# A change to a kernel

A Trainium2 kernel in Tile. Each change is traced through the code before it is run; then its result is given, and at the end why.

## The inputs

From the reference program:

~~~python
D_MODEL = 2048
BATCH = 1
SEQ = 256
DEPTH = 1
N_BRANCH = 4
BRANCH_WIDTH = 512
EPS = 1e-6
N_MOD = 6
DA_HEADS = 4
DA_QK_DIM = 64
DA_V_DIM = 128
Q_BLOCK = 128
N_BUCKETS = 32
MAX_DISTANCE = 128
ML_HEADS = 4
ML_DIM = 128
ML_CONV = 4
GLA_HEADS = 4
GLA_DK = 64
GLA_DV = 128
GLA_RANK = 16
GLA_TAU = 16.0
CHUNK = 64
S5_CH = 16
S5_GROUPS = BRANCH_WIDTH // S5_CH
S5_STATE = 64
FFN_HIDDEN = -(-(8 * D_MODEL) // (3 * 256)) * 256
DA_QK_W = DA_HEADS * 2 * DA_QK_DIM
DA_V_W = DA_HEADS * DA_V_DIM
ML_W = ML_HEADS * ML_DIM
GLA_K_W = GLA_HEADS * GLA_DK
GLA_V_W = GLA_HEADS * GLA_DV
IN_SPLITS = (DA_QK_W, DA_QK_W, DA_V_W,
             ML_W, ML_W, ML_W, ML_W, ML_HEADS, ML_HEADS,
             GLA_K_W, GLA_K_W, GLA_V_W, GLA_V_W, GLA_RANK,
             BRANCH_WIDTH)
IN_WIDTH = sum(IN_SPLITS)
kernel_name = 'hybrid_gated_parallel_mixer_trunk'
~~~

The reference program's inputs, by name, type and shape:

~~~text
x: float32 [1, 256, 2048]
c: float32 [1, 2048]
ada_w: float32 [1, 2048, 12288]
ada_b: float32 [1, 12288]
norm_g: float32 [1, 4, 2048]
w_in: float32 [1, 2048, 5656]
rel_bias: float32 [32, 4]
diff_lambda: float32 [1, 4, 64]
ml_conv: float32 [1, 4, 1024]
ml_gate_b: float32 [1, 2, 4]
gla_wa2: float32 [1, 16, 256]
gla_ba: float32 [1, 256]
s5_a_re: float32 [1, 32, 64]
s5_a_im: float32 [1, 32, 64]
s5_log_dt: float32 [1, 32]
s5_b_re: float32 [1, 32, 64, 16]
s5_b_im: float32 [1, 32, 64, 16]
s5_c_re: float32 [1, 32, 16, 64]
s5_c_im: float32 [1, 32, 16, 64]
s5_d: float32 [1, 32, 16]
s5_glu_w: float32 [1, 512, 512]
s5_glu_b: float32 [1, 512]
w_branch: float32 [1, 4, 512, 2048]
w_gate: float32 [1, 4, 2048, 2048]
b_gate: float32 [1, 4, 2048]
w_out: float32 [1, 2048, 2048]
ffn_w_in: float32 [1, 2048, 11264]
ffn_w_out: float32 [1, 5632, 2048]
~~~

## The kernel

This version passes the check below.

~~~python
import math
from contextlib import ExitStack
import numpy as np
import concourse.bass as bass
import concourse.tile as tile
from concourse import mybir
from concourse._compat import with_exitstack
F32 = mybir.dt.float32
F32R = mybir.dt.float32r
I32 = mybir.dt.int32
AF = mybir.ActivationFunctionType
ALU = mybir.AluOpType
AX = mybir.AxisListType
PSUM = bass.MemoryType.PSUM
DRAM = bass.MemoryType.DRAM
P = 128
SEQ = 256
D = 2048
NK = D // P
HID = 5632
NJ = HID // P
EPS = 1e-6
LAM_INIT = 0.8 - 0.6 * math.exp(-0.3 * 0)
ROUNDS = (4, 4, 4, 4)
CH = 1024
NB = 4
NR = 3
NF4 = 15
NA = 4
NPRE = 1
AR = (0.5, 0.5, 0.5, 0.5)
AB = 1
NATIVE = ()
S5R = (0.67, 0.67, 0.67, 0.67)
NLEAD = 4
GROUPS = ("gl_r", "gl_v", "da_q", "da_k", "da_v", "s5_u", "ml_q", "ml_k", "ml_v", "ml_o", "gl_qk")
TOKEN_MAJOR = ("da_v", "ml_v", "ml_o", "gl_v", "gl_r")
NEG = -1.0e30
MAGIC = 12582912.0
TWO_PI = 2.0 * math.pi
PI_LO = 3.1415925
VP = {}
_o = 0
for _n, _w in (("ada_b", 96), ("norm_g", 64), ("b_gate", 64), ("glu_b", 4), ("s5_d", 4), ("gla_ba", 2),
               ("conv", 32), ("a_re", 16), ("a_im", 16), ("log_dt", 16), ("ml_gb", 2)):
    VP[_n] = (_o, _o + _w)
    _o += _w
VPW = _o
@with_exitstack
def trunk(ctx: ExitStack, tc: tile.TileContext, A: dict, out: bass.AP, dbg=None):
    nc = tc.nc
    ve, se, te, sy = nc.vector, nc.scalar, nc.tensor, nc.sync
    def tt(o, a, b, op):
        return ve.tensor_tensor(out=o, in0=a, in1=b, op=op)
    def ts(o, a, s1, s2, op0, op1=None):
        if op1 is None:
            return ve.tensor_scalar(out=o, in0=a, scalar1=s1, scalar2=None, op0=op0)
        return ve.tensor_scalar(out=o, in0=a, scalar1=s1, scalar2=s2, op0=op0, op1=op1)
    def stt(o, a, s, b, op0, op1, accum=None):
        return ve.scalar_tensor_tensor(out=o, in0=a, scalar=s, in1=b, op0=op0, op1=op1, accum_out=accum)
    def act(o, i, f, bias=None, scale=None, accum=None):
        kw = {}
        if bias is not None:
            kw["bias"] = bias
        if scale is not None:
            kw["scale"] = scale
        if accum is not None:
            kw["accum_out"] = accum
        return se.activation(out=o, in_=i, func=f, **kw)
    def mm(o, l, r, start, stop):
        return te.matmul(o, lhsT=l, rhs=r, start=start, stop=stop, skip_group_check=True)
    def tap(name, ap):
        if dbg is not None and name in dbg:
            sy.dma_start(dbg[name], ap)
    MUL, ADD, SUB, MAX, MIN = ALU.mult, ALU.add, ALU.subtract, ALU.max, ALU.min
    cp = ctx.enter_context(tc.tile_pool(name="cp", bufs=1))
    ring = ctx.enter_context(tc.tile_pool(name="ring", bufs=1))
    hxp = ctx.enter_context(tc.tile_pool(name="hxp", bufs=NK))
    pmm = ctx.enter_context(tc.tile_pool(name="pmm", bufs=4, space=PSUM))
    pmx = ctx.enter_context(tc.tile_pool(name="pmx", bufs=2, space=PSUM))
    ps5 = ctx.enter_context(tc.tile_pool(name="ps5", bufs=1, space=PSUM))
    def mmtile():
        return pmm.tile([P, 512], F32, name="mmt", tag="mmt")
    def mxtile():
        return pmx.tile([P, 512], F32, name="mxt", tag="mxt")
    early = [None]
    def load(src, ada=False):
        if ada and early[0] is not None:
            raw = early[0].tile([P, 2048], F32, name="raw0", tag="raw0", bufs=NA)
        else:
            raw = ring.tile([P, 2048], F32, name="raw", tag="raw", bufs=NR)
        w = src.shape[-1]
        sy.dma_start(raw[:, :w], src)
        return raw[:, :w]
    def split(raw, pool=None, nb=NB):
        pool = pool or ring
        parts = []
        for h in range(0, raw.shape[-1], CH):
            s = raw[:, h : min(h + CH, raw.shape[-1])]
            n = s.shape[-1]
            hi = pool.tile([P, CH], F32R, name="whi", tag="whi", bufs=nb)
            lo = pool.tile([P, CH], F32R, name="wlo", tag="wlo", bufs=nb)
            se.copy(hi[:, :n], s)
            tt(lo[:, :n], s, hi[:, :n].bitcast(F32), SUB)
            parts.append((hi, lo))
        def get(off, width):
            hi, lo = parts[off // CH]
            o = off % CH
            return hi[:, o : o + width], lo[:, o : o + width]
        return get
    def weights(src, pool=None, nb=NB):
        return split(load(src), pool, nb)
    cb = cp.tile([P, D], F32, name="cb")
    vp = cp.tile([P, VPW], F32, name="vp")
    ones = cp.tile([P, P], F32, name="ones")
    ve.memset(ones, 1.0)
    epst = cp.tile([P, 1], F32, name="epst")
    ve.memset(epst, EPS)
    def V(name):
        a, b = VP[name]
        return vp[:, a:b]
    mixers = ExitStack()
    f4 = mixers.enter_context(tc.tile_pool(name="f4", bufs=NF4))
    first = ExitStack()
    fp = first.enter_context(tc.tile_pool(name="fp", bufs=1))
    early[0] = fp
    def f4t(name):
        return f4.tile([P, 4, 256], F32, name=name, tag="f4")
    for q in range(2):
        t = f4t("crow").rearrange("p a b -> p (a b)")
        sy.dma_start(t[0:1, :], A["c_row"][:, q * 1024 : q * 1024 + 1024])
        for b in range(2):
            ps = mmtile()
            mm(ps, ones[0:1, :], t[0:1, b * 512 : b * 512 + 512], True, True)
            c = q * 1024 + b * 512
            act(cb[:, c : c + 512], ps, AF.Silu)
    ada = cp.tile([P, 96], F32, name="ada")
    def ada_tile(v, j):
        raw = load(A["ada"][v, j], ada=True)
        col = ada[:, v * 16 + j : v * 16 + j + 1]
        stt(raw, raw, 1.0, cb, MUL, MUL, accum=col)
        if v > 1 and j == 15:
            tt(ada[:, v * 16 : v * 16 + 16], ada[:, v * 16 : v * 16 + 16], vp[:, v * 16 : v * 16 + 16], ADD)
    for j in range(NPRE):
        ada_tile(0, j)
        ada_tile(1, j)
    sy.dma_start(vp, A["vp"])
    xq = []
    for q in range(4):
        t = f4t(f"xT{q}")
        sy.dma_start(t, A["xT"][:, 4 * q : 4 * q + 4, :])
        xq.append(t)
    pss = mxtile()
    for q in range(4):
        sq = f4t("sq")
        act(sq, xq[q], AF.Square)
        for k in range(4):
            mm(pss[:, :256], ones, sq[:, k, :], q == 0 and k == 0, q == 3 and k == 3)
    rb = fp.tile([P, 256], F32, name="rb")
    act(rb, pss[:, :256], AF.Sqrt, bias=epst, scale=1.0 / D)
    ve.reciprocal(out=rb, in_=rb)
    amul = cp.tile([P, 32], F32, name="amul")
    hx = []
    def chunks():
        for j in range(NK):
            for v in range(2):
                if j >= NPRE:
                    ada_tile(v, j)
                    yield
            x = xq[j // 4][:, j % 4, :]
            tt(ada[:, j : 32 : 16], ada[:, j : 32 : 16], vp[:, j : 32 : 16], ADD)
            t = hxp.tile([P, 512], F32R, name="hx", tag="hx")
            a = amul[:, j : j + 1]
            stt(a, ada[:, 16 + j : 17 + j], 1.0, vp[:, 96 + j : 97 + j], ADD, MUL)
            stt(x, x, a, rb, MUL, MUL)
            act(x, x, AF.Identity, bias=ada[:, j : j + 1])
            se.copy(t[:, 0:256], x)
            tt(t[:, 256:512], x, t[:, 0:256].bitcast(F32), SUB)
            hx.append(t)
            yield
    chunk_steps = chunks()
    def mm3(o, whl, xhl, start, stop):
        wh, wl = whl
        mm(o, wh, xhl[:, 0:256], start, False)
        mm(o, wh, xhl[:, 256:512], False, False)
        mm(o, wl, xhl[:, 0:256], False, stop)
    def mm3t(o, whl, xhl, tok, start, stop):
        wh, wl = whl
        xh = xhl[:, tok * P : tok * P + P]
        xl = xhl[:, 256 + tok * P : 256 + tok * P + P]
        mm(o, xh, wh, start, False)
        mm(o, xh, wl, False, False)
        mm(o, xl, wh, False, stop)
    proj = {}
    held = {"gl_r": [mxtile(), mxtile()],
            "gl_v": [ps5.tile([P, 512], F32, name="hs0", tag="ys"), ps5.tile([P, 512], F32, name="hs1", tag="bu")]}
    small = cp.tile([P, 256], F32, name="small")
    def group_mm(gname, banks, get, ks, f, l):
        for b in range(2):
            if gname in TOKEN_MAJOR:
                for i, (o, k) in enumerate(ks):
                    mm3t(banks[b], get(o * 512, 512), hx[k], b, f and i == 0, l and i == len(ks) - 1)
            else:
                for n in range(2):
                    for i, (o, k) in enumerate(ks):
                        mm3(banks[b][:, n * 256 : n * 256 + 256], get(o * 512 + (2 * b + n) * P, P),
                            hx[k], f and n == 0 and i == 0, l and i == len(ks) - 1)
    def group_out(gname, banks, first):
        if first:
            proj[gname] = f4t(gname)
        flat = proj[gname].rearrange("p a b -> p (a b)")
        for b in range(2):
            dst = flat[:, b * 512 : b * 512 + 512]
            if first:
                se.copy(dst, banks[b])
            else:
                tt(dst, banks[b], dst, ADD)
    def need(j):
        while len(hx) <= j:
            next(chunk_steps)
    k0 = 0
    for r, kr in enumerate(ROUNDS):
        last = r == len(ROUNDS) - 1
        ahead = 0 if last else 3 * ROUNDS[r + 1]
        rest = GROUPS
        if r == 0:
            lead, rest = GROUPS[:NLEAD], GROUPS[NLEAD:]
            lb = {g: held[g] if g in held else [mmtile(), mmtile()] for g in lead}
            for ka in range(0, kr, 2):
                kb = min(ka + 2, kr)
                need(kb - 1)
                for g, gname in enumerate(lead):
                    get = weights(A["w_in0"][g][:, ka * 512 : kb * 512])
                    group_mm(gname, lb[gname], get, [(k - ka, k) for k in range(ka, kb)], ka == 0, kb == kr)
            for gname in lead:
                if gname not in held:
                    group_out(gname, lb[gname], True)
        need(k0 + kr - 1)
        for i, gname in enumerate(rest):
            g = GROUPS.index(gname)
            gets = [weights(A[f"w_in{r}"][g][:, c : min(c + 2048, kr * 512)]) for c in range(0, kr * 512, 2048)]
            def get(off, width):
                return gets[off // 2048](off % 2048, width)
            keep = gname in held
            banks = held[gname] if keep else [mmtile(), mmtile()]
            group_mm(gname, banks, get, [(k, k0 + k) for k in range(kr)], r == 0 or not keep, True)
            if not keep or last:
                group_out(gname, banks, r == 0 or keep)
            for _ in range(ahead * (i + 1) // len(rest) - ahead * i // len(rest)):
                next(chunk_steps)
        get = weights(A[f"w_sm{r}"])
        bank = mmtile()
        for k in range(kr):
            mm3(bank[:, :256], get(k * P, P), hx[k0 + k], k == 0, k == kr - 1)
        if r == 0:
            se.copy(small, bank[:, :256])
        else:
            tt(small, bank[:, :256], small, ADD)
        k0 += kr
    for n in GROUPS:
        tap(n, proj[n])
    tap("small", small)
    tap("ada", ada)
    first.close()
    early[0] = None
    mt = mixers.enter_context(tc.tile_pool(name="mt", bufs=2, reuse_waits="tile"))
    def A1(shape, name):
        return mt.tile(shape, F32, name=name, tag="A1", bufs=6)
    def A2(shape, name):
        return mt.tile(shape, F32, name=name, tag="A2", bufs=5)
    ident = cp.tile([P, P], F32, name="ident")
    sy.dma_start(ident, A["ident"])
    tri = mt.tile([P, P], F32, name="tri", tag="tri", bufs=1)
    sy.dma_start(tri, A["tri"])
    biasT = f4t("biasT")
    nlam = mt.tile([P, 1], F32, name="nlam", tag="nlam", bufs=1)
    dpool = mixers.enter_context(tc.tile_pool(name="dpool", bufs=1, space=DRAM))
    otag = {}
    def otile(i, h):
        t = mt.tile([P, 256], F32, name=f"o{i}{h}", tag="o", bufs=8)
        otag[i, h] = t
        return t
    def put_o(i, src):
        for h in range(4):
            ps = mxtile()
            for tb in range(2):
                te.transpose(ps[:, tb * P : tb * P + P], src[:, tb, h * P : h * P + P], ident)
            se.copy(otile(i, h), ps[:, 0:256])
            yield
    def rms_scale(ss, n, c):
        act(ss, ss, AF.Sqrt, bias=epst[: ss.shape[0]], scale=1.0 / n)
        ve.reciprocal(out=ss, in_=ss)
        if c != 1.0:
            ts(ss, ss, c, None, MUL)
    def mixer_da():
        oh = A2([33, 384], "oh")
        sy.dma_start(oh, A["onehot"])
        rl = mt.tile([33, 4], F32, name="rl", tag="rl", bufs=1)
        sy.dma_start(rl, A["relb"])
        flip = A1([P, P], "flip")
        sy.dma_start(flip, A["flip"])
        dl = A1([P, 256], "dl")
        sy.dma_start(dl, A["dlam"].broadcast_to([P, 256]))
        ps = mxtile()
        mm(ps[:4, :384], rl, oh, True, True)
        srow = A2([4, 384], "srow")
        se.copy(srow, ps[:4, :384])
        sd = dpool.tile([4, 384], F32, name="sd")
        sy.dma_start(sd, srow)
        hank = f4t("hank")
        src = bass.AP(tensor=sd.tensor, offset=sd.offset, ap=[[1, P], [384, 4], [1, 256]])
        sy.dma_start(hank, src)
        yield
        for hp in range(2):
            ps = mxtile()
            for n in range(2):
                mm(ps[:, n * 256 : n * 256 + 256], flip, hank[:, 2 * hp + n, :], n == 0, True)
            se.copy(biasT[:, 2 * hp : 2 * hp + 2, :].rearrange("p a b -> p (a b)"), ps)
        dv = dl.rearrange("p (a b d) -> p a b d", a=2, b=2)
        pr = A1([P, 2, 64], "pr")
        tt(pr, dv[:, :, 0, :], dv[:, :, 1, :], MUL)
        d2 = mt.tile([P, 2], F32, name="d2", tag="d2", bufs=1)
        ve.tensor_reduce(out=d2, in_=pr, axis=AX.X, op=ADD)
        act(d2, d2, AF.Exp)
        tt(nlam, d2[:, 1:2], d2[:, 0:1], SUB)
        ts(nlam, nlam, LAM_INIT, None, SUB)
        tap("biasT", biasT)
        yield
        q, k, v = proj["da_q"], proj["da_k"], proj["da_v"].rearrange("p a b -> p (a b)").rearrange(
            "p (t f) -> p t f", t=2)
        ob = f4t("oda").rearrange("p a b -> p (a b)").rearrange("p (t f) -> p t f", t=2)
        ss = mt.tile([P, 8], F32, name="ssa", tag="ssa", bufs=1)
        for h in range(4):
            L = [A2([P, 384], "lg") for _ in range(2)]
            st = mt.tile([P, 12], F32, name="st", tag="st")
            for m in range(2):
                ps = mxtile()
                pr = slice(m * 64, m * 64 + 64)
                mm(ps[:, 0:P], q[pr, h, 0:P], k[pr, h, 0:P], True, True)
                mm(ps[:, P:384], q[pr, h, P:256], k[pr, h, :], False, True)
                stt(L[m][:, 0:P], ps[:, 0:P], 0.125, biasT[:, h, P:256], MUL, ADD)
                stt(L[m][:, P:384], ps[:, P:384], 0.125, biasT[:, h, :], MUL, ADD)
            yield
            for tb, js in ((0, slice(0, P)), (1, slice(P, 384))):
                for m in range(2):
                    c = 2 * tb + m
                    ve.tensor_reduce(out=st[:, c : c + 1], in_=L[m][:, js], axis=AX.X, op=MAX, negate=True)
                    act(L[m][:, js], L[m][:, js], AF.Exp, bias=st[:, c : c + 1], accum=st[:, 4 + c : 5 + c])
            ve.reciprocal(out=st[:, 8:12], in_=st[:, 4:8])
            ts(st[:, 9:12:2], st[:, 9:12:2], nlam, None, MUL)
            yield
            for tb in range(2):
                J = P * (tb + 1)
                js = slice(0, P) if tb == 0 else slice(P, 384)
                c = 8 + 2 * tb
                ts(L[0][:, js], L[0][:, js], st[:, c : c + 1], None, MUL)
                stt(L[0][:, js], L[1][:, js], st[:, c + 1 : c + 2], L[0][:, js], MUL, ADD)
                pt = mxtile()
                for jb in range(tb + 1):
                    te.transpose(pt[:, jb * P : jb * P + P], L[0][:, (tb + jb) * P : (tb + jb) * P + P], ident)
                pT = A1([P, 256], "pT")
                se.copy(pT[:, :J], pt[:, :J])
                yield
                po = mxtile()
                for jb in range(tb + 1):
                    mm(po[:, :P], pT[:, jb * P : jb * P + P], v[:, jb, h * P : h * P + P], jb == 0, jb == tb)
                o = ob[:, tb, h * P : h * P + P]
                se.copy(o, po[:, :P])
                junk = A1([P, P], "jk")
                act(junk, o, AF.Square, accum=ss[:, tb * 4 + h : tb * 4 + h + 1])
            yield
        rms_scale(ss, P, 1.0 - LAM_INIT)
        o8 = ob.rearrange("p t (h e) -> p (t h) e", h=4)
        tt(o8, o8, ss.unsqueeze(2).broadcast_to([P, 8, P]), MUL)
        tap("o_a", ob)
        yield
        yield from put_o(0, ob)
    def log_sigmoid(z, e):
        act(e, z, AF.Abs)
        act(e, e, AF.Exp, scale=-1.0)
        act(e, e, AF.Ln, bias=1.0)
        stt(z, z, 0.0, e, MIN, SUB)
    def mixer_ml():
        sel = A2([4, 4, P], "sel")
        sy.dma_start(sel, A["sel"])
        qc, kc = f4t("mlqc"), f4t("mlkc")
        for src, dst, t0 in ((proj["ml_q"], qc, 0), (proj["ml_k"], kc, 4)):
            for j in range(4):
                w = V("conv")[:, (t0 + j) * 4 : (t0 + j) * 4 + 4]
                act(dst[:, j, :], src[:, j, :], AF.Copy, scale=w[:, 3:4])
                for s in (1, 2, 3):
                    stt(dst[:, j, s:], src[:, j, : 256 - s], w[:, 3 - s : 4 - s], dst[:, j, s:], MUL, ADD)
                yield
            act(dst, dst, AF.Silu)
            yield
        so = proj["ml_o"]
        act(so, so, AF.Sigmoid)
        ps = mxtile()
        mm(ps[:4, 0:256], ident[:, 0:4], small, True, True)
        mm(ps[:4, 256:512], ident[:, 4:8], small, False, True)
        gb = V("ml_gb")
        u = A1([4, 256], "mlu")
        lf = A1([4, 256], "mlf")
        act(u, ps[:4, 0:256], AF.Identity, bias=gb[:4, 0:1])
        act(lf, ps[:4, 256:512], AF.Identity, bias=gb[:4, 1:2])
        log_sigmoid(lf, A1([4, 256], "mle"))
        yield
        cm = A1([4, 256], "mcm")
        Bc = A1([4, 256], "mB")
        zr4 = A1([4, 256], "mz")
        ve.memset(zr4, 0.0)
        ve.tensor_tensor_scan(out=Bc, data0=zr4, data1=lf, initial=0.0, op0=ADD, op1=ADD)
        tt(u, u, Bc, SUB)
        ve.tensor_tensor_scan(out=cm, data0=zr4, data1=u, initial=0.0, op0=ADD, op1=MAX)
        tt(Bc, Bc, cm, ADD)
        act(Bc, Bc, AF.Exp, scale=-1.0)
        yield
        psc = mxtile()
        for b in range(2):
            mm(psc[:, b * 4 : b * 4 + 4], u[:, b * P : b * P + P], ident[:4, 0:4], b == 0, True)
        for b in range(2):
            mm(psc[:, 8 + b * 4 : 12 + b * 4], Bc[:, b * P : b * P + P], ident[:4, 0:4], False, True)
        col = mt.tile([P, 16], F32, name="mcol", tag="mcol", bufs=1)
        se.copy(col, psc[:, 0:16])
        yield
        v = proj["ml_v"].rearrange("p a b -> p (a b)").rearrange("p (t f) -> p t f", t=2)
        sov = so.rearrange("p a b -> p (a b)").rearrange("p (t f) -> p t f", t=2)
        ob = f4t("oml").rearrange("p a b -> p (a b)").rearrange("p (t f) -> p t f", t=2)
        trib = tri.unsqueeze(1).broadcast_to([P, 4, P])
        for hp in range(2):
            pb = mxtile()
            for n in range(2):
                mm(pb[:, n * 256 : n * 256 + 256], sel[:, 2 * hp + n, :], cm, n == 0, True)
            M = A2([P, 4, P], "mM")
            tt(M, pb.rearrange("p (a b) -> p a b", b=P), trib, ADD)
            E = []
            for n in range(2):
                h = 2 * hp + n
                e = A2([P, 384], "mE")
                act(e[:, 0:128], M[:, 2 * n, :], AF.Exp, bias=col[:, h : h + 1])
                act(e[:, 128:256], pb[:, n * 256 + 128 : n * 256 + 256], AF.Exp, bias=col[:, h : h + 1])
                act(e[:, 256:384], M[:, 2 * n + 1, :], AF.Exp, bias=col[:, 4 + h : 5 + h])
                E.append(e)
            yield
            for n in range(2):
                h = 2 * hp + n
                e = E[n]
                ps = mxtile()
                mm(ps[:, 0:256], kc[:, h, 0:P], qc[:, h, :], True, True)
                mm(ps[:, 256:384], kc[:, h, P:256], qc[:, h, P:256], False, True)
                stt(e, ps[:, 0:384], float(P) ** -0.5, e, MUL, MUL)
                yield
                nm = mxtile().rearrange("p (t f) -> p t f", t=2)
                hs = slice(h * P, h * P + P)
                mm(nm[:, 0, 0:P], e[:, 0:128], v[:, 0, hs], True, True)
                mm(nm[:, 0, P : P + 1], e[:, 0:128], ones[:, 0:1], False, True)
                mm(nm[:, 1, 0:P], e[:, 128:256], v[:, 0, hs], False, False)
                mm(nm[:, 1, 0:P], e[:, 256:384], v[:, 1, hs], False, True)
                mm(nm[:, 1, P : P + 1], e[:, 128:256], ones[:, 0:1], False, False)
                mm(nm[:, 1, P : P + 1], e[:, 256:384], ones[:, 0:1], False, True)
                dn = mt.tile([P, 2], F32, name="mdn", tag="mdn")
                act(dn, nm[:, :, P], AF.Abs)
                tt(dn, dn, col[:, 8 + h : 16 : 4], MAX)
                ve.reciprocal(out=dn, in_=dn)
                for tb in range(2):
                    stt(ob[:, tb, hs], nm[:, tb, 0:P], dn[:, tb : tb + 1], sov[:, tb, hs], MUL, MUL)
                yield
        tap("o_b", ob)
        yield from put_o(1, ob)
    def mixer_gl():
        act(proj["gl_r"], proj["gl_r"], AF.Silu)
        wa = A1([P, 256], "wa")
        sy.dma_start(wa, A["wa2"])
        masks = f4t("gmask").rearrange("p a b -> p (a b)").rearrange("p (l j) -> p l j", l=8)
        sy.dma_start(masks, A["gmask"])
        ps = mxtile()
        for n in range(2):
            mm(ps[:, n * 256 : n * 256 + 256], wa[:, n * P : n * P + P], small, n == 0, True)
        z = A2([P, 512], "gz")
        for n in range(2):
            act(z[:, n * 256 : n * 256 + 256], ps[:, n * 256 : n * 256 + 256], AF.Identity,
                bias=V("gla_ba")[:, n : n + 1])
        log_sigmoid(z, A2([P, 512], "gle"))
        yield
        bc = A2([P, 512], "gbc")
        zero = A1([P, 256], "gzero")
        ve.memset(zero, 0.0)
        for n in range(2):
            ve.tensor_tensor_scan(out=bc[:, n * 256 : n * 256 + 256], data0=zero,
                                  data1=z[:, n * 256 : n * 256 + 256], initial=0.0, op0=ADD, op1=ADD)
        qk = proj["gl_qk"].rearrange("p a b -> p (a b)")
        v = proj["gl_v"].rearrange("p a b -> p (a b)").rearrange("p (t f) -> p t f", t=2)
        att = f4t("gatt").rearrange("p a b -> p (a b)").rearrange("p (r h j) -> p r h j", r=2, h=4)
        ve.memset(att, 0.0)
        atx = A2([P, 2, 2, P], "gatx")
        yield
        def products(qs, ks, lvl):
            for par in range(2):
                ps = mxtile().rearrange("p (h j) -> p h j", h=4)
                pr = slice(par * 64, par * 64 + 64)
                if lvl == "x":
                    for hh in range(2):
                        o = hh * 256
                        mm(ps[:, hh, :], ks[pr, o : o + P], qs[pr, o + P : o + 256], hh == 0, True)
                    se.copy(atx[:, par], ps[:, 0:2, :])
                else:
                    for c in range(4):
                        o = c * P
                        mm(ps[:, c, :], ks[pr, o : o + P], qs[pr, o : o + P], c == 0, True)
                    ve.copy_predicated(
                        out=att[:, par],
                        mask=masks[:, lvl : lvl + 1, :].bitcast(I32).broadcast_to([P, 4, P]), data=ps)
        products(qk[:, 0:512], qk[:, 512:1024], 7)
        yield
        for li, L in enumerate((128, 64, 32, 16, 8, 4, 2, 1)):
            nb = 512 // (2 * L)
            E = A2([P, 512], "gE")
            bv = bc.rearrange("p (n l) -> p n l", l=2 * L)
            tt(E.rearrange("p (n l) -> p n l", l=2 * L), bv,
               bv[:, :, L - 1 : L].broadcast_to([P, nb, 2 * L]), SUB)
            act(E, E, AF.Abs)
            act(E, E, AF.Exp, scale=-1.0 / 16.0)
            qe = A2([P, 512], "gqe")
            ke = A2([P, 512], "gke")
            tt(qe, qk[:, 0:512], E, MUL)
            tt(ke, qk[:, 512:1024], E, MUL)
            yield
            products(qe, ke, "x" if L == 128 else li - 1)
            yield
        ob = f4t("ogl").rearrange("p a b -> p (a b)").rearrange("p (t f) -> p t f", t=2)
        rr = proj["gl_r"].rearrange("p a b -> p (a b)").rearrange("p (t f) -> p t f", t=2)
        for tb in range(2):
            ps = mxtile()
            for h in range(4):
                hs = slice(h * P, h * P + P)
                mm(ps[:, hs], att[:, h % 2, (h // 2) * 2 + tb, :], v[:, tb, hs], h == 0, tb == 0)
                if tb == 1:
                    mm(ps[:, hs], atx[:, h % 2, h // 2, :], v[:, 0, hs], False, True)
            ss = mt.tile([P, 4], F32, name="gss", tag="gss")
            for h in range(4):
                junk = A1([P, P], "jk")
                act(junk, ps[:, h * P : h * P + P], AF.Square, scale=0.125, accum=ss[:, h : h + 1])
            rms_scale(ss, P, 0.125)
            for h in range(4):
                hs = slice(h * P, h * P + P)
                stt(ob[:, tb, hs], ps[:, hs], ss[:, h : h + 1], rr[:, tb, hs], MUL, MUL)
            yield
        tap("o_c", ob)
        yield from put_o(2, ob)
    def mixer_s5():
        sp = mt.tile([P, 20, 16], F32, name="sp", tag="sp", bufs=1)
        are, aim, ldt = V("a_re"), V("a_im"), V("log_dt")
        (dt, mag, th, k_, r_, si, co, t0, t1, den, nr, ni, fr, fi, ph, pl, t2, t3) = (sp[:, i, :] for i in range(18))
        act(dt, ldt, AF.Exp)
        tt(mag, dt, are, MUL)
        act(mag, mag, AF.Exp)
        tt(th, dt, aim, MUL)
        ts(k_, th, 1.0 / TWO_PI, MAGIC, MUL, ADD)
        ts(k_, k_, MAGIC, None, SUB)
        c1 = 6.28125
        c2 = float(np.array(int(np.float32(TWO_PI - c1).view(np.int32)) & ~0xFFF, np.int32).view(np.float32))
        c3 = TWO_PI - c1 - c2
        stt(r_, k_, -c1, th, MUL, ADD)
        stt(r_, k_, -c2, r_, MUL, ADD)
        stt(r_, k_, -c3, r_, MUL, ADD)
        ts(r_, r_, PI_LO, -PI_LO, MIN, MAX)
        act(si, r_, AF.Sin)
        act(t0, r_, AF.Abs)
        hp = mt.tile([P, 1], F32, name="hp", tag="hp", bufs=1)
        ve.memset(hp, math.pi / 2)
        act(co, t0, AF.Sin, bias=hp, scale=-1.0)
        yield
        ts(ph, r_, 1.0 / TWO_PI, 192.0, MUL, ADD)
        ts(ph, ph, 192.0, None, SUB)
        stt(pl, ph, -c1, r_, MUL, ADD)
        stt(pl, ph, -c2, pl, MUL, ADD)
        stt(pl, ph, -c3, pl, MUL, ADD)
        ts(pl, pl, 1.0 / TWO_PI, None, MUL)
        stt(nr, co, 1.0, mag, MUL, MUL)
        ts(nr, nr, -1.0, None, ADD)
        tt(ni, si, mag, MUL)
        tt(den, are, are, MUL)
        tt(t0, aim, aim, MUL)
        tt(den, den, t0, ADD)
        ve.reciprocal(out=den, in_=den)
        tt(fr, nr, are, MUL)
        tt(t0, ni, aim, MUL)
        tt(fr, fr, t0, ADD)
        tt(fr, fr, den, MUL)
        tt(fi, ni, are, MUL)
        tt(t0, nr, aim, MUL)
        tt(fi, fi, t0, SUB)
        tt(fi, fi, den, MUL)
        yield
        iota = mt.tile([P, 256], F32, name="iota", tag="iota", bufs=1)
        sy.dma_start(iota, A["iota"])
        u = proj["s5_u"]
        z = u
        def sbt(shape, name):
            return mt.tile(shape, F32, name=name, tag="sb", bufs=5)
        for n in range(4):
            bd = sbt([P, 2, 4, 32], "bd")
            sy.dma_start(bd, A["s5_b"][:, :, 4 * n : 4 * n + 4, :])
            cd = sbt([P, 2, 4, 32], "cd")
            sy.dma_start(cd, A["s5_c"][:, :, 4 * n : 4 * n + 4, :])
            ts(cd[:, 1], cd[:, 1], -1.0, None, MUL)
            frb = fr[:, 4 * n : 4 * n + 4].unsqueeze(2).broadcast_to([P, 4, 32])
            fib = fi[:, 4 * n : 4 * n + 4].unsqueeze(2).broadcast_to([P, 4, 32])
            ba = sbt([P, 2, 4, 32], "ba")
            bb = sbt([P, 2, 4, 32], "bb")
            for c in range(2):
                tt(ba[:, c], bd[:, c], frb, MUL)
                tt(bb[:, c], bd[:, 1 - c], fib, MUL)
            tt(ba[:, 0], ba[:, 0], bb[:, 0], SUB)
            tt(ba[:, 1], ba[:, 1], bb[:, 1], ADD)
            bbT = sbt([P, 2, P], "bbT")
            pb = ps5.tile([P, 2, 256], F32, name="bu", tag="bu")
            for c in range(2):
                te.transpose(pb[:, c, 0:P], ba[:, c].rearrange("p t f -> p (t f)"), ident)
            se.copy(bbT, pb[:, :, 0:P])
            yield
            ys = ps5.tile([P, 256], F32, name="ys", tag="ys")
            for ii in range(4):
                i = 4 * n + ii
                rows = slice(ii * 32, ii * 32 + 32)
                cs = mt.tile([P, 2, 256], F32, name="cs", tag="cs")
                fx = mt.tile([P, 256], F32, name="fx", tag="fx", bufs=1)
                ts(fx, iota, ph[:, i : i + 1], MAGIC, MUL, ADD)
                ts(fx, fx, MAGIC, None, SUB)
                stt(fx, iota, ph[:, i : i + 1], fx, MUL, SUB)
                stt(fx, iota, pl[:, i : i + 1], fx, MUL, ADD)
                ts(fx, fx, 0.5, -0.5, MIN, MAX)
                act(cs[:, 1], fx, AF.Sin, scale=2 * PI_LO)
                act(fx, fx, AF.Abs)
                act(cs[:, 0], fx, AF.Sin, bias=hp, scale=-2 * PI_LO)
                if i == 0:
                    tap("cs0", cs)
                bu = ps5.tile([P, 2, 256], F32, name="bu", tag="bu")
                for c in range(2):
                    mm(bu[:, c, :], bbT[rows, c, :], u[rows, n, :], c == 0, True)
                Cb = cs[:, 0:1, :].broadcast_to([P, 2, 256])
                Sb = cs[:, 1:2, :].broadcast_to([P, 2, 256])
                pc = mt.tile([P, 2, 256], F32, name="pc", tag="s5w", bufs=4)
                pq = mt.tile([P, 2, 256], F32, name="pq", tag="s5w", bufs=4)
                tt(pc, bu, Cb, MUL)
                tt(pq, bu, Sb, MUL)
                tt(pc[:, 0], pc[:, 0], pq[:, 1], ADD)
                tt(pc[:, 1], pc[:, 1], pq[:, 0], SUB)
                zz = mt.tile([P, 2, 256], F32, name="zz", tag="s5w", bufs=4)
                mg = mag[:, i : i + 1].broadcast_to([P, 256])
                for c in range(2):
                    ve.tensor_tensor_scan(out=zz[:, c, :], data0=mg, data1=pc[:, c, :], initial=0.0,
                                          op0=MUL, op1=ADD)
                yield
                xc = mt.tile([P, 2, 256], F32, name="xc", tag="s5w", bufs=4)
                xs = mt.tile([P, 2, 256], F32, name="xs", tag="s5w", bufs=4)
                tt(xc, zz, Cb, MUL)
                tt(xs, zz, Sb, MUL)
                tt(xc[:, 0], xc[:, 0], xs[:, 1], SUB)
                tt(xc[:, 1], xc[:, 1], xs[:, 0], ADD)
                for c in range(2):
                    mm(ys[rows, :], cd[:, c, ii, :], xc[:, c, :], c == 0, c == 1)
                yield
            stt(z[:, n, :], u[:, n, :], V("s5_d")[:, n : n + 1], ys, MUL, ADD)
            tap(f"y{n}", z[:, n, :])
            act(z[:, n, :], z[:, n, :], AF.Gelu_apprx_tanh)
            yield
        gw = load(A["glu_w"])
        for n in range(4):
            pg = mxtile()
            for k in range(4):
                mm(pg[:, :256], gw[:, k * 512 + n * P : k * 512 + n * P + P], z[:, k, :], k == 0, k == 3)
            sg = mt.tile([P, 256], F32, name="sg", tag="fx", bufs=1)
            act(sg, pg[:, :256], AF.Sigmoid, bias=V("glu_b")[:, n : n + 1])
            tt(otile(3, n), sg, z[:, n, :], MUL)
            yield
    done = [0]
    adacc = [0]
    todo = [(v, j) for v in (2, 3, 4) for j in range(NK)]
    def take_ada(n):
        for _ in range(n):
            if todo:
                ada_tile(*todo.pop(0))
    sig = {}
    def gate_unit(i, n):
        if n % 4 == 0:
            sig[i, n // 4] = f4t(f"sig{i}{n // 4}")
        get = weights(A["w_gate"][i, n])
        if n % 2 == 0:
            gate_unit.bank = mmtile()
        bank = gate_unit.bank[:, (n % 2) * 256 : (n % 2) * 256 + 256]
        for k in range(NK):
            mm3(bank, get(k * P, P), hx[k], k == 0 and n % 2 == 0, k == NK - 1)
        act(sig[i, n // 4][:, n % 4, :], bank, AF.Identity, bias=V("b_gate")[:, i * 16 + n : i * 16 + n + 1])
        if n == NK - 1:
            for q in range(4):
                act(sig[i, q], sig[i, q], AF.Sigmoid)
    merged = []
    osplit = {}
    def branch_unit(i, ng):
        native = i in NATIVE
        if native:
            raw = load(A["w_branch"][i, ng])
        else:
            if ng == 0:
                for k in range(4):
                    tag, n = ("s5w", 4) if i == 3 else ("A2", 5)
                    t = mt.tile([P, 512], F32R, name="os", tag=tag, bufs=n)
                    se.copy(t[:, 0:256], otag[i, k])
                    tt(t[:, 256:512], otag[i, k], t[:, 0:256].bitcast(F32), SUB)
                    osplit[i, k] = t
            get = weights(A["w_branch"][i, ng])
        take_ada(AB)
        for b in range(2):
            bank = mmtile()
            for n in range(2):
                for k in range(4):
                    c = k * 512 + (2 * b + n) * P
                    o = bank[:, n * 256 : n * 256 + 256]
                    f = n == 0 and k == 0
                    if native:
                        mm(o, raw[:, c : c + P], otag[i, k], f, k == 3)
                    else:
                        mm3(o, get(c, P), osplit[i, k], f, k == 3)
            s = sig[i, ng].rearrange("p a b -> p (a b)")[:, b * 512 : b * 512 + 512]
            tt(s, bank, s, MUL)
            if i > 0:
                m = sig[0, ng].rearrange("p a b -> p (a b)")[:, b * 512 : b * 512 + 512]
                tt(m, m, s, ADD)
            if i == 3:
                for n in range(2):
                    t = hxp.tile([P, 512], F32R, name="mx", tag="hx")
                    merged.append(t)
                    mv = m[:, n * 256 : n * 256 + 256]
                    se.copy(t[:, 0:256], mv)
                    tt(t[:, 256:512], mv, t[:, 0:256].bitcast(F32), SUB)
    def chain(*gs):
        for g in gs:
            yield from g
    serial, s5 = chain(mixer_da(), mixer_ml(), mixer_gl()), mixer_s5()
    def drive(g, steps):
        for _ in range(steps):
            if next(g, "end") == "end":
                return
    def until(g, i):
        while (i, 3) not in otag:
            next(g)
    def gates(i):
        for n in range(NK):
            gate_unit(i, n)
            drive(serial, 3)
            done[0] += S5R[i]
            while done[0] >= 1:
                done[0] -= 1
                drive(s5, 1)
            adacc[0] += AR[i]
            while adacc[0] >= 1:
                adacc[0] -= 1
                take_ada(1)
    gates(0)
    gates(1)
    until(serial, 1)
    for i in range(2):
        for ng in range(4):
            branch_unit(i, ng)
    gates(2)
    until(serial, 2)
    for ng in range(4):
        branch_unit(2, ng)
    gates(3)
    until(s5, 3)
    for ng in range(4):
        branch_unit(3, ng)
    for i in range(4):
        tap(f"mg{i}", sig[0, i])
    mixers.close()
    late = ctx.enter_context(tc.tile_pool(name="late", bufs=1, reuse_waits="tile"))
    x1 = []
    for tok in range(2):
        t = late.tile([P, D], F32, name=f"x1_{tok}")
        sy.dma_start(t, A["x_tok"][tok])
        x1.append(t)
    rowd = ctx.enter_context(tc.tile_pool(name="rowd", bufs=2, space=DRAM))
    def gate_row(v, gidx):
        g = cp.tile([P, 16], F32, name=f"gcol{v}")
        tt(g, ada[:, v * 16 : v * 16 + 16], V("norm_g")[:, gidx * 16 : gidx * 16 + 16], MUL)
        ps = mxtile()
        te.transpose(ps[:16, :P], g, ident)
        gt = cp.tile([16, P], F32, name=f"grow{v}", tag="grow")
        se.copy(gt, ps[:16, :P])
        row = rowd.tile([16, P], F32, name=f"rowd{v}", tag="rowd")
        sy.dma_start(row, gt)
        return row.rearrange("a b -> (a b)").unsqueeze(0)
    hid_stack = ExitStack()
    mid = hid_stack.enter_context(tc.tile_pool(name="mid", bufs=1, reuse_waits="tile"))
    gm = mid.tile([P, D], F32, name="gm")
    sy.dma_start(gm, gate_row(2, 1).broadcast_to([P, D]))
    mixt = [mid.tile([P, D], F32, name=f"mixt{tok}") for tok in range(2)]
    def sqsum(src, dst):
        j = mid.tile([P, 512], F32, name="sqj", tag="sqj", bufs=1)
        act(j, src, AF.Square, accum=dst)
    def token_major(src, xhl, nkq, cg, out_fn, ahead=1, pool=None, nb=NB):
        banks = [mmtile(), mmtile()]
        kq = 0
        while kq < nkq:
            n = ahead if kq == nkq - ahead else 1
            gets = [weights(src[cg, kq + i], pool, nb) for i in range(n)]
            for tok in range(2):
                for i in range(n):
                    for k in range(4):
                        mm3t(banks[tok], gets[i](k * 512, 512), xhl[4 * (kq + i) + k], tok,
                             kq + i == 0 and k == 0, kq + i == nkq - 1 and k == 3)
                if kq + n == nkq:
                    out_fn(tok, banks[tok])
            kq += n
    st1 = [mid.tile([P, 12], F32, name=f"st1_{tok}") for tok in range(2)]
    h2 = []
    def second_norm(tok):
        st = st1[tok]
        ve.tensor_reduce(out=st[:, 4:5], in_=st[:, 0:4], axis=AX.X, op=ADD)
        rms_scale(st[:, 4:5], D, 1.0)
        for q in range(4):
            cs_ = slice(q * 512, q * 512 + 512)
            stt(x1[tok][:, cs_], mixt[tok][:, cs_], st[:, 4:5], x1[tok][:, cs_], MUL, ADD)
            act(mixt[tok][:, cs_], x1[tok][:, cs_], AF.Square, accum=st[:, 5 + q : 6 + q])
        ve.tensor_reduce(out=st[:, 9:10], in_=st[:, 5:9], axis=AX.X, op=ADD)
        rms_scale(st[:, 9:10], D, 1.0)
        tap(f"x1_{tok}", x1[tok])
        for q in range(4):
            cs_ = slice(q * 512, q * 512 + 512)
            ts(mixt[tok][:, cs_], x1[tok][:, cs_], st[:, 9:10], None, MUL)
            ps = mxtile()
            for i in range(4):
                te.transpose(ps[:, i * P : i * P + P], mixt[tok][:, (4 * q + i) * P : (4 * q + i) * P + P], ident)
            for i in range(4):
                j = 4 * q + i
                if tok == 0:
                    h2.append(hxp.tile([P, 512], F32R, name=f"h2_{j}", tag="hx"))
                hf = mid.tile([P, P], F32, name="hf2", tag="hf2", bufs=2)
                ts(hf, ps[:, i * P : i * P + P], amul[:, 16 + j : 17 + j], ada[:, 48 + j : 49 + j], MUL, ADD)
                hi = h2[j][:, tok * P : tok * P + P]
                se.copy(hi, hf)
                tt(h2[j][:, 256 + tok * P : 256 + tok * P + P], hf, hi.bitcast(F32), SUB)
    def mix_out(cg):
        cs_ = slice(cg * 512, cg * 512 + 512)
        def f(tok, bank):
            sqsum(bank, st1[tok][:, cg : cg + 1])
            tt(mixt[tok][:, cs_], bank, gm[:, cs_], MUL)
            if cg == 3:
                second_norm(tok)
        return f
    for cg in range(4):
        take_ada(len(todo))
        if cg < 3:
            token_major(A["w_out"], merged, 4, cg, mix_out(cg))
        else:
            token_major(A["w_out"], merged, 4, cg, mix_out(cg), 4, mid, 8)
        if cg == 0:
            act(st1[0][:, 11:12], st1[0][:, 0:1], AF.Sqrt)
            stt(amul[:, 16:32], ada[:, 64:80], 1.0, vp[:, 96 + 32 : 96 + 48], ADD, MUL)
    hid_stack.close()
    hp_ = ctx.enter_context(tc.tile_pool(name="hp", bufs=1, reuse_waits="tile"))
    hid = []
    for j in range(NJ):
        bank = mmtile()
        gets = [weights(A["ffn_in"][j, s]) for s in range(2)]
        order = [(k, s) for s in range(2) for k in range(NK)] if j else [(k, s) for k in range(NK) for s in range(2)]
        for k, s in order:
            mm3(bank[:, s * 256 : s * 256 + 256], gets[s](k * P, P), h2[k], s == 0 and k == 0, k == NK - 1)
        sa = hp_.tile([P, 256], F32, name="sa", tag="sa", bufs=2)
        act(sa, bank[:, 0:256], AF.Silu)
        tt(sa, bank[:, 256:512], sa, MUL)
        t = hp_.tile([P, 512], F32R, name=f"hid{j}")
        se.copy(t[:, 0:256], sa)
        tt(t[:, 256:512], sa, t[:, 0:256].bitcast(F32), SUB)
        hid.append(t)
        if j % 2 == 0 and j // 2 < NK:
            ada_tile(5, j // 2)
    grow = gate_row(5, 3)
    gf = []
    for q in range(4):
        t = hxp.tile([P, 512], F32, name="gf", tag="hx")
        sy.dma_start(t, grow[:, q * 512 : q * 512 + 512].broadcast_to([P, 512]))
        gf.append(t)
    st2 = [cp.tile([P, 6], F32, name=f"st2_{tok}") for tok in range(2)]
    yt = {}
    def ffn_out(cg):
        def f(tok, bank):
            jt = hxp.tile([P, 512], F32, name="jt", tag="hx")
            act(jt, bank, AF.Square, accum=st2[tok][:, cg : cg + 1])
            y = hxp.tile([P, 512], F32, name="yt", tag="hx")
            tt(y, bank, gf[cg], MUL)
            yt[tok, cg] = y
        return f
    for cg in range(4):
        token_major(A["ffn_out"], hid, NJ // 4, cg, ffn_out(cg), 2 if cg == 3 else 1)
        if cg == 0:
            act(st2[0][:, 5:6], st2[0][:, 0:1], AF.Sqrt)
    for tok in range(2):
        rs = st2[tok][:, 4:5]
        ve.tensor_reduce(out=rs, in_=st2[tok][:, 0:4], axis=AX.X, op=ADD)
        rms_scale(rs, D, 1.0)
        for cg in range(4):
            xs = x1[tok][:, cg * 512 : cg * 512 + 512]
            stt(xs, yt[tok, cg], rs, xs, MUL, ADD)
            (sy if cg % 2 == 0 else se).dma_start(out[tok, :, cg * 512 : cg * 512 + 512], xs)
def layout(i):
    f = np.float32
    c_ = np.ascontiguousarray
    a = {}
    x = np.asarray(i["x"], f)[0]
    a["x_tok"] = c_(x.reshape(2, P, D))
    a["xT"] = c_(x.T.reshape(NK, P, SEQ).transpose(1, 0, 2))
    a["c_row"] = c_(np.asarray(i["c"], f).reshape(1, D))
    a["ada"] = c_(np.asarray(i["ada_w"], f)[0].T.reshape(6, NK, P, D))
    def fm(v, n):
        return np.asarray(v, f).reshape(n, P).T
    def st(v):
        return np.asarray(v, f).reshape(16, P).T
    vp = np.zeros((P, VPW), f)
    def put(name, arr):
        s, e = VP[name]
        vp[: arr.shape[0], s:e] = arr
    put("ada_b", fm(i["ada_b"], 96))
    put("norm_g", fm(i["norm_g"], 64))
    put("b_gate", fm(i["b_gate"], 64))
    put("glu_b", fm(i["s5_glu_b"], 4))
    put("s5_d", fm(i["s5_d"], 4))
    put("gla_ba", fm(i["gla_ba"], 2))
    put("conv", np.asarray(i["ml_conv"], f)[0].reshape(4, 8, P).transpose(2, 1, 0).reshape(P, 32))
    put("a_re", st(i["s5_a_re"]))
    put("a_im", st(i["s5_a_im"]))
    put("log_dt", st(np.repeat(np.asarray(i["s5_log_dt"], f).reshape(32, 1), 64, axis=1)))
    put("ml_gb", np.asarray(i["ml_gate_b"], f)[0].T)
    a["vp"] = vp
    w = np.asarray(i["w_in"], f)[0]
    start = {"da_q": 0, "da_k": 512, "da_v": 1024, "ml_q": 1536, "ml_k": 2048, "ml_v": 2560, "ml_o": 3072,
             "gl_qk": 3592, "gl_v": 4104, "gl_r": 4616, "s5_u": 5144}
    sm = np.zeros((D, P), f)
    sm[:, 0:8] = w[:, 3584:3592]
    sm[:, 8:24] = w[:, 5128:5144]
    k0 = 0
    for r, kr in enumerate(ROUNDS):
        rows = slice(k0 * P, (k0 + kr) * P)
        a[f"w_in{r}"] = np.stack([w[rows, start[g] : start[g] + 512].reshape(kr, P, 512).transpose(1, 0, 2)
                                  .reshape(P, kr * 512) for g in GROUPS])
        a[f"w_sm{r}"] = c_(sm[rows].reshape(kr, P, P).transpose(1, 0, 2).reshape(P, kr * P))
        k0 += kr
    a["w_gate"] = c_(np.asarray(i["w_gate"], f)[0].reshape(4, NK, P, NK, P).transpose(0, 3, 2, 1, 4)
                     .reshape(4, NK, P, D))
    a["w_branch"] = c_(np.asarray(i["w_branch"], f)[0].reshape(4, 4, P, 4, 512).transpose(0, 3, 2, 1, 4)
                       .reshape(4, 4, P, D))
    a["w_out"] = c_(np.asarray(i["w_out"], f)[0].reshape(4, 4, P, 4, 512).transpose(3, 0, 2, 1, 4)
                    .reshape(4, 4, P, D))
    a["ffn_in"] = c_(np.asarray(i["ffn_w_in"], f)[0].reshape(NK, P, 2, NJ, P).transpose(3, 2, 1, 0, 4)
                     .reshape(NJ, 2, P, D))
    a["ffn_out"] = c_(np.asarray(i["ffn_w_out"], f)[0].reshape(11, 4, P, 4, 512).transpose(3, 0, 2, 1, 4)
                      .reshape(4, 11, P, D))
    a["glu_w"] = c_(np.asarray(i["s5_glu_w"], f)[0].reshape(4, P, 512).transpose(1, 0, 2).reshape(P, D))
    wa = np.zeros((P, 256), f)
    wa[8:24] = np.asarray(i["gla_wa2"], f)[0]
    a["wa2"] = wa
    a["dlam"] = c_(np.asarray(i["diff_lambda"], f).reshape(1, 256))
    a["relb"] = np.concatenate([np.asarray(i["rel_bias"], f), np.full((1, 4), NEG, f)])
    def bd(v, chan_first):
        v = np.asarray(v, f)[0]
        v = v.transpose(0, 2, 1) if chan_first else v
        o = np.zeros((P, 16, 32), f)
        for t in range(16):
            for g in range(2):
                o[g * 64 : g * 64 + 64, t, g * 16 : g * 16 + 16] = v[2 * t + g]
        return o
    a["s5_b"] = np.stack([bd(i["s5_b_re"], False), bd(i["s5_b_im"], False)], axis=1)
    a["s5_c"] = np.stack([bd(i["s5_c_re"], True), bd(i["s5_c_im"], True)], axis=1)
    a["ident"] = np.eye(P, dtype=f)
    a["flip"] = c_(np.eye(P, dtype=f)[::-1])
    jj, tt_ = np.meshgrid(np.arange(P), np.arange(P), indexing="ij")
    a["tri"] = np.where(jj <= tt_, 0.0, NEG).astype(f)
    gm = np.zeros((P, 8, P), f)
    for li, L in enumerate((64, 32, 16, 8, 4, 2, 1)):
        gm[:, li, :] = ((jj < tt_) & (jj // (2 * L) == tt_ // (2 * L)) & (jj // L != tt_ // L)).astype(f)
    gm[:, 7, :] = np.eye(P, dtype=f)
    a["gmask"] = gm
    sel = np.zeros((4, 4, P), f)
    for h in range(4):
        sel[h, h, :] = -1.0
    a["sel"] = sel
    n = 255 - np.arange(384)
    nf = np.maximum(n, 1).astype(f)
    big = 16 + (np.log(nf / f(16)) / f(math.log(8.0)) * f(16)).astype(np.int32)
    bucket = np.where(n < 16, n, np.minimum(big, 31))
    oh = np.zeros((33, 384), f)
    for m in range(384):
        oh[32 if n[m] < 0 else bucket[m], m] = 1.0
    a["onehot"] = oh
    a["iota"] = np.broadcast_to(np.arange(256, dtype=f), (P, 256)).copy()
    return a
def kernel(**inputs):
    import concourse.bacc as _bacc
    from concourse.bass_utils import run_bass_kernel_spmd as _run
    nc = _bacc.Bacc("TRN2", target_bir_lowering=False, num_devices=1)
    host = layout(inputs)
    arrays, aps = {}, {}
    for name, arr in host.items():
        arrays[f"in_{name}"] = arr
        aps[name] = nc.dram_tensor(f"in_{name}", arr.shape, F32, kind="ExternalInput").ap()
    out = nc.dram_tensor("out_x", (2, P, D), F32, kind="ExternalOutput").ap()
    with tile.TileContext(nc) as tc:
        trunk(tc, aps, out)
    r = _run(nc, [arrays], core_ids=[0])
    return r.results[0]["out_x"].reshape(1, SEQ, D)
~~~

## The check

Each version is built for the chip and then run in the instruction-level simulator with its race detector on. The run must end, and the outputs must be finite and agree with the reference within bounds. A version can fail by a data race, a semaphore race, a deadlock, NaN or inf, wrong values, a read of memory that it has not written, or a refusal by the build. The simulator fills memory that was never written with NaN and refuses most reads of bytes that still belong to an earlier tile. Tile gives a tile its slot at its first write; tiles of one tag take their slots in the order in which the code first writes them, while other ready work may be reordered; a deadlock over slots is found when the kernel is built. The race detector takes semaphore waits and drains, with what follows from them, as order. Queue order serves between TensorE's matmuls and transposes, except in the row-tile case below; on another engine it does not order a compute instruction's write after an earlier compute instruction's read, whatever the distance. It also counts as data races, when nothing orders them, two engines on one PSUM bank and 32-partition quadrant, reads included; two matmuls from different row tiles of one tiling mode into one bank and quadrant; and two Pool instructions in which different Q7 cores both read or both write the same 16 partitions, the cores being counted from each operand's start partition. A wait on an engine's compute instruction covers its earlier compute instructions. Most reads of SBUF or PSUM bytes last written under another tensor's name are refused, padding included.

## Change 1, to the kernel above

~~~diff
--- before.py
+++ after.py
@@ -27,6 +27,8 @@
 NR = 3
 NF4 = 15
 NA = 4
+HP = 300
+SER = 3
 NPRE = 1
 AR = (0.5, 0.5, 0.5, 0.5)
 AB = 1
@@ -748,7 +750,7 @@
     def gates(i):
         for n in range(NK):
             gate_unit(i, n)
-            drive(serial, 3)
+            drive(serial, SER)
             done[0] += S5R[i]
             while done[0] >= 1:
                 done[0] -= 1
@@ -804,6 +806,7 @@
         kq = 0
         while kq < nkq:
             n = ahead if kq == nkq - ahead else 1
+            take_ada(1)
             gets = [weights(src[cg, kq + i], pool, nb) for i in range(n)]
             for tok in range(2):
                 for i in range(n):
@@ -815,7 +818,7 @@
             kq += n
     st1 = [mid.tile([P, 12], F32, name=f"st1_{tok}") for tok in range(2)]
     h2 = []
-    def second_norm(tok):
+    def residual(tok):
         st = st1[tok]
         ve.tensor_reduce(out=st[:, 4:5], in_=st[:, 0:4], axis=AX.X, op=ADD)
         rms_scale(st[:, 4:5], D, 1.0)
@@ -826,6 +829,8 @@
         ve.tensor_reduce(out=st[:, 9:10], in_=st[:, 5:9], axis=AX.X, op=ADD)
         rms_scale(st[:, 9:10], D, 1.0)
         tap(f"x1_{tok}", x1[tok])
+    def second_norm(tok):
+        st = st1[tok]
         for q in range(4):
             cs_ = slice(q * 512, q * 512 + 512)
             ts(mixt[tok][:, cs_], x1[tok][:, cs_], st[:, 9:10], None, MUL)
@@ -844,13 +849,18 @@
     def mix_out(cg):
         cs_ = slice(cg * 512, cg * 512 + 512)
         def f(tok, bank):
-            sqsum(bank, st1[tok][:, cg : cg + 1])
-            tt(mixt[tok][:, cs_], bank, gm[:, cs_], MUL)
-            if cg == 3:
-                second_norm(tok)
+            if cg < 3:
+                sqsum(bank, st1[tok][:, cg : cg + 1])
+                tt(mixt[tok][:, cs_], bank, gm[:, cs_], MUL)
+                return
+            with tc.high_priority(offset=HP * tok):
+                sqsum(bank, st1[tok][:, cg : cg + 1])
+                tt(mixt[tok][:, cs_], bank, gm[:, cs_], MUL)
+                residual(tok)
+            second_norm(tok)
         return f
     for cg in range(4):
-        take_ada(len(todo))
+        take_ada(len(todo) - (12, 8, 4, 0)[cg])
         if cg < 3:
             token_major(A["w_out"], merged, 4, cg, mix_out(cg))
         else:
~~~

### Trace

1. Hunks in order.
 - Constants `HP = 300` and `SER = 3` are added.
 - In `gates`, `drive(serial, 3)` becomes `drive(serial, SER)`. It drives the mixer generators and their tags.
 - In `token_major`, `take_ada(1)` is called before each `gets`. It touches `todo`, the `raw` ring (3 slots), and `ada` columns 32 to 79.
 - `second_norm` is cut in two. `residual(tok)` uses `st1`, `mixt`, `x1` and `epst`. `second_norm(tok)` uses `mixt`, `mxt` banks, `hf2`, and `h2` in tag `hx`.
 - In `mix_out`, cg 3 runs `sqsum`, `tt` and `residual` inside `tc.high_priority(offset=HP * tok)`, with `second_norm` outside it.
 - In the cg loop, `take_ada(len(todo))` becomes `take_ada(len(todo) - (12, 8, 4, 0)[cg])`.

2. `SER`. Its value is 3, a module global read at call time, so `drive(serial, SER)` takes the same three steps. No instruction differs up to the end of the branch phase.

3. The ada hunks. Question: does holding back 12, 8 and 4 tiles leave `ada[:, 64:80]` unwritten when `stt(amul[:, 16:32], ada[:, 64:80], ...)` is traced after cg 0? `ada[:, 64:80]` belongs to v = 4, and its bias is added only at j = 15, the last entry of `todo`. So the queue length at that point decides.
 - `todo` starts with 3 x 16 = 48 entries.
 - `gates(i)` adds `AR[i]` = 0.5 per unit, which is exact in floating point. Unit 0 gives 0.5 and takes none. Unit 1 gives 1.0 and takes one. Unit 15 takes the eighth. `adacc` returns to 0, so four calls take 32.
 - `branch_unit` calls `take_ada(AB)` with `AB = 1`, outside the `native` test. Four branches times four `ng` make 16.
 - 32 + 16 = 48, so `todo` is empty before `mixers.close()`. The last entry, (4, 15), is popped in `branch_unit(3, 3)`.

4. Trips of the cg loop with `len(todo)` = 0. The arguments are -12, -8, -4 and 0. `range` of each is empty, so nothing is popped and nothing raises. In the old code the argument was 0 each time. All `ada` columns 32 to 79 are written, with their bias, before `gate_row(2, 1)` reads columns 32 to 47. The stale-modulation suspicion closes on the 48 count.

5. `take_ada(1)` in `token_major`. It runs four times for each of cg 0, 1 and 2, once for cg 3 with ahead 4, and again in the FFN output. Each time `if todo:` is false, so no `raw` slot is taken and nothing is added between the weight loads. The name `take_ada` is bound in `trunk` well before `token_major` is called. `ada_tile(5, j)` in the FFN is called directly and is unaffected.

6. Names in the split function. `residual` defines `st = st1[tok]`. The new `second_norm` defines it again before `ts(..., st[:, 9:10], None, MUL)`. Column 9 is written by the reduce and `rms_scale` in `residual`, which is called first for the same tok. `residual` fills `st[:, 5:9]` through `accum=`, and `st[:, 0:4]` by cg 0 to 3. At cg 3, `sqsum` writes column 3 before `residual` reduces 0:4. Both `residual` and `second_norm` are defined before any call of `f`. The traced instruction sequence is the same as before: `sqsum`, `tt`, the old first part, the old second part. Only the priorities differ.

7. tok 0 at cg 3. The offset is 300 x 0 = 0, so the shift asked for is none. tok 1: offset 300. Between the end of tok 0's residual and tok 1's `sqsum`, the code traces `second_norm(0)` with 4 x (1 + 4 + 12) = 68 instructions, and 4 x 4 x 3 = 48 matmuls. So the block for tok 1 can be picked ahead of all 68. Question: does it need anything of `second_norm(0)`, or overwrite anything that block reads? It reads `banks[1]`, `gm`, `x1[1]`, `mixt[1]`, `st1[1]` and `epst`. It writes `mixt[1]`, `x1[1]`, `st1[1]` and one `sqj`. `second_norm(0)` reads `x1[0]`, `st1[0]`, `amul` and `ada`, and writes `mixt[0]`, `ps`, `hf` and `h2`. The sets are disjoint apart from constants. Priority does not remove a dependency. `sqsum` needs the last matmul of `banks[1]`, so it cannot rise above the 48 matmuls it reads.

8. `sqj` has one slot. Its writers are cg 0 to 3, with tok 0 then tok 1 in each. The new priority might want the tok 1 tile of cg 3 first, but tiles of one tag are first written in code order. The tok 0 tile is written by one `act` and has no other reader, so it frees at once. It depends on nothing in tok 1, so there is no cycle.

9. Slot cycle over `hx`. The tag has 16 slots. In cg 3 all are held by `merged`, and `h2[0]` is first written by `se.copy(hi, hf)` in `second_norm(0)`. `merged[j]` is still read by tok 1's matmuls, traced after it. Those matmuls need `banks[1]` and the weights. With ahead 4 and pool `mid`, `nb` 8, the four loads make 8 pairs of `whi`/`wlo`, so all pairs are resident for both toks. `banks[1]` is taken at the first tok 1 matmul. The four `mmt` slots hold the previous pair, whose readers (cg 2's `sqsum` and `tt`) depend on nothing later. So the tok 1 matmuls finish, `merged` frees, and `h2` proceeds. While it waits, at most two `hf2` and two `mxt` tiles are outstanding.

10. Question: can the raised block be placed in a queue in front of something it depends on? Its ScalarE and VectorE parts depend on matmuls, which depend on splits of the weights; these are traced earlier and depend on nothing in the block. With that, a schedule that allots slots as work becomes ready leaves no loop here. The matmuls themselves keep ordinary priority, and neither `h2` nor `hf2` is touched inside the `with`.

11. PSUM. `sqsum` (ScalarE) and `tt` (VectorE) both read `banks[1]`. The Trainium skill's PSUM page counts two engines on one bank and quadrant as a collision, reads included. They are different engines' accesses to one tile, and Tile orders same-bank pairs within a tensor, whatever the priority. The transposes of `second_norm(0)` go to `mxt` banks, which are other banks than the live `mmt` tile.

12. `mixt[tok]` hazards. In `residual` the `stt` reads `mixt[tok]` slice q, then `act(mixt[tok]...)` overwrites it as scratch, and later `ts` in `second_norm` overwrites it again for the transposes. This is VectorE read, ScalarE write, VectorE write on one tile, tracked across the priority boundary just as inside it. Bytes, shapes and tile counts do not change, so there is no space question.

13. Weighing. The ada hunks and `SER` are inert: `todo` is empty by exact count. The split keeps order and names. The riskiest new thing is the raised `residual(1)` overtaking `second_norm(0)`. It closes on disjoint tiles, and on the raised work depending only on matmuls that need no slot of `second_norm(0)`. What remains is the printed call `tc.high_priority(offset=...)`, with offset 0 for tok 0, whose definition is not in the code shown. Nothing printed speaks against it. The forecast is that the version passes.

Verdict before the run: it passes the check (chance of passing: 92 in 100).

### Result

The version passed the check.

## Why change 1 passed

A near version read memory that it had not written, or went out of bounds:

~~~text
RuntimeError: Attempt to read data for sbuf tensor ada_101 (id: 12) accessed memory that's partially uninitialized
~~~

From that version to this one:

~~~diff
--- before.py
+++ after.py
@@ -31,8 +31,8 @@
 SER = 3
 NPRE = 1
-AR = (.25,.25,.5,.5)
+AR = (0.5, 0.5, 0.5, 0.5)
 AB = 1
 NATIVE = ()
-S5R = (.75,.75,.6,.6)
+S5R = (0.67, 0.67, 0.67, 0.67)
 NLEAD = 4
 GROUPS = ("gl_r", "gl_v", "da_q", "da_k", "da_v", "s5_u", "ml_q", "ml_k", "ml_v", "ml_o", "gl_qk")
~~~

The place that could break is the holding back of ada tiles: `take_ada(len(todo) - (12, 8, 4, 0)[cg])`, ahead of `stt(amul[:, 16:32], ada[:, 64:80], 1.0, ...)` traced after cg 0. `AR = (0.5, 0.5, 0.5, 0.5)` keeps it right. `gates` takes 4 x 8 = 32 tiles and `branch_unit` takes 16, which is all 48 of `todo`, so nothing is left to hold back.

The near version has `AR = (.25,.25,.5,.5)`: 4 + 4 + 8 + 8 = 24, plus 16 is 40, and 8 remain. At cg 0 the argument is 8 - 12 = -4, so none are popped. The four `take_ada(1)` calls in `token_major` take four, leaving (4, 12) to (4, 15). The `stt` then reads `ada` columns 76 to 79 unwritten, and the message names `ada_101` as partially uninitialized. It names no instruction, so that this `stt` is the reader is likely, from the code. The old `take_ada(len(todo))` would have drained all 8 first (not run). `S5R` does not alter the ada count. The deciding rule, that never-written memory may as a rule not be read, comes from the check and the message.

On a chip. No chip run of this version is shown, and a pass in the simulator leaves that open.

The trace in hindsight. The forecast was right. Step 3 decided it: 32 + 16 = 48, with (4, 15) popped in `branch_unit(3, 3)`. Step 4 follows, with arguments -12, -8, -4 and 0.

Step 9 is false where it says "The four `mmt` slots hold the previous pair": a pair is two tiles, so four slots hold the pairs of cg 1 and cg 2, and cg 3 reuses those of cg 1. Its conclusion stands.

Step 10's "leaves no loop" rested on a guess about the scheduler, and step 13 left the unprinted definition of `tc.high_priority` open. The pass settles both in the build and simulator for this version.

To carry over. When deferred work is held back by a fixed amount, count the queue at that point from the rate constants, and check that every entry a later whole-range read needs is popped before that read.
